# A change to a kernel

A Trainium2 kernel in Tile for eight cores. Each change is traced through the code before it is run; then its result is given, and at the end why.

## The inputs

From the reference program:

~~~python
D_MODEL = 2048
BATCH = 1
SEQ = 256
DEPTH = 1
SG_GROUPS = 8
SG_GROUP_DIM = 128
SG_WIDTH = SG_GROUPS * SG_GROUP_DIM
SG_CHUNK = 128
N_HEADS = 8
N_KV_HEADS = 2
HEAD_DIM = 128
Q_PER_KV = N_HEADS // N_KV_HEADS
Q_WIDTH = N_HEADS * HEAD_DIM
KV_WIDTH = N_KV_HEADS * HEAD_DIM
WINDOW = 128
BLOCK = 128
ROPE_THETA = 500000.0
ROT_DIM = HEAD_DIM // 4
N_BRANCHES = 2
D_FF = 5632
CONV_WIDTH = 3
EPS = 1e-6
MASK_VALUE = -1e30
IN_WIDTH = 2 * SG_WIDTH + Q_WIDTH + 2 * KV_WIDTH + N_BRANCHES * D_MODEL
kernel_name = "hybrid_sgmlp_swa_sink_convffn_block"
_drawn_inputs = setup_float32
def setup_float32(seed: int = 0) -> dict:
    key = jax.random.key(0)
    ks = jax.random.split(key, 20)
    f32 = jnp.float32
    def nrm(k, shape, scale):
        return jax.random.normal(k, shape, f32) * scale
    def gain(k, n):
        return 1.0 + 0.05 * jax.random.normal(k, (DEPTH, n), f32)
    return {
        "x": nrm(ks[0], (BATCH, SEQ, D_MODEL), 1.0),
        "norm_mix_pre": gain(ks[1], D_MODEL),
        "w_in": nrm(ks[2], (DEPTH, D_MODEL, IN_WIDTH), D_MODEL ** -0.5),
        "sg_ln_g": gain(ks[3], SG_WIDTH),
        "sg_ln_b": nrm(ks[4], (DEPTH, SG_WIDTH), 0.02),
        "sg_w": nrm(ks[5], (DEPTH, SG_GROUPS, SG_CHUNK, SG_CHUNK), SG_CHUNK ** -0.5),
        "sg_b": 1.0 + nrm(ks[6], (DEPTH, SG_GROUPS, SG_CHUNK), 0.05),
        "attn_sink": nrm(ks[7], (DEPTH, N_HEADS), 1.0),
        "w_branch_a": nrm(ks[8], (DEPTH, SG_WIDTH, D_MODEL), SG_WIDTH ** -0.5),
        "w_branch_b": nrm(ks[9], (DEPTH, Q_WIDTH, D_MODEL), Q_WIDTH ** -0.5),
        "w_out": nrm(ks[10], (DEPTH, D_MODEL, D_MODEL), D_MODEL ** -0.5),
        "norm_mix_post": gain(ks[11], D_MODEL),
        "norm_ffn_pre": gain(ks[12], D_MODEL),
        "w_up": nrm(ks[13], (DEPTH, D_MODEL, 2 * D_FF), D_MODEL ** -0.5),
        "conv_w": nrm(ks[14], (DEPTH, CONV_WIDTH, 2 * D_FF), CONV_WIDTH ** -0.5),
        "conv_b": nrm(ks[15], (DEPTH, 2 * D_FF), 0.01),
        "w_down": nrm(ks[16], (DEPTH, D_FF, D_MODEL), D_FF ** -0.5),
        "norm_ffn_post": gain(ks[17], D_MODEL),
    }
def setup_float32(seed=0):
    import zlib
    import numpy as np
    out = dict(_drawn_inputs(seed))
    spreads = {}
    factors = {'sg_ln_b': 5.192, 'attn_sink': 42.656, 'conv_b': 6.996}
    for name, (base, spread) in spreads.items():
        noise = np.random.default_rng([zlib.crc32(name.encode()), seed]).standard_normal(out[name].shape)
        drawn = base * np.exp(spread * noise) if base else spread * noise
        out[name] = __import__('jax').numpy.asarray(drawn.astype(out[name].dtype))
    for name, factor in factors.items():
        out[name] = (out[name] * factor).astype(out[name].dtype)
    return out
def setup_inputs():
    return {k: jnp.asarray(v).astype(jnp.bfloat16) for k, v in setup_float32(0).items()}
~~~

## The kernel

This version passes the check below. Lines that stand in the diff are not repeated here, as marked.

~~~python
import numpy as np
import ml_dtypes
from concourse import mybir
import concourse.bass as bass
ALL = ("core_a", "core_b", "hbm")
BF = mybir.dt.bfloat16
F32 = mybir.dt.float32
AF = mybir.ActivationFunctionType
OP = mybir.AluOpType
AX = mybir.AxisListType
ET = mybir.EngineType
P = 128
D = 2048
KD = 16
FF = 5632
FC = 704
EPS = 1e-6
SC = float(128 ** -0.5)
def input_shard_spec():
    return {
        "sg_ln_g": (None, ALL),
        "sg_ln_b": (None, ALL),
        "sg_w": (None, ALL, None, None),
        "sg_b": (None, ALL, None),
        "attn_sink": (None, ALL),
        "w_branch_a": (None, None, ALL),
        "w_branch_b": (None, None, ALL),
        "w_out": (None, None, ALL),
        "norm_mix_post": (None, ALL),
        "w_down": (None, None, ALL),
        "norm_ffn_post": (None, ALL),
    }
def _tables():
    pos = np.arange(256, dtype=np.float32)
    inv = np.float32(500000.0) ** (-np.arange(0, 32, 2, dtype=np.float32) / np.float32(32))
    ang = pos[:, None] * inv[None, :].astype(np.float32)
    cos, sin = np.cos(ang), np.sin(ang)
    rot = np.concatenate([cos, cos, -sin, sin], 1)
    one = np.concatenate([np.ones((256, 32)), np.zeros((256, 32))], 1)
    rope = np.zeros((8, 128, 2, 2, 64), np.float32)
    for c in range(8):
        for j, t in enumerate((rot, rot if c in (0, 2) else one)):
            rope[c, :, :, j, :] = t.reshape(2, 128, 64).transpose(1, 0, 2)
    i = np.arange(128)
    m0 = np.where(i[None, :] > i[:, None], -1e30, 0.0)
    m1 = np.where(i[None, :] < i[:, None], -1e30, 0.0)
    cb = np.concatenate([np.eye(128), m0, m1], 1).astype(ml_dtypes.bfloat16)
    return np.ascontiguousarray(cb), np.ascontiguousarray(rope.reshape(8, 128, 256))
def kernel(tc, ins, outs):
    nc = tc.nc
    cb_np, rope_np = _tables()
    cb_d = nc.inline_tensor(cb_np, name="const_b")
    rope_d = nc.inline_tensor(rope_np, name="const_rope")
    with (
        tc.sbuf_pool(name="sb", bufs=1) as sb,
        tc.psum_pool(name="ps", bufs=1) as psp,
        nc.allow_non_contiguous_dma(reason="column slices"),
        tc.manual_schedule(engines={ET.PE, ET.DVE, ET.Activation, ET.Pool, ET.SP}),
    ):
        _emit(tc, nc, sb, psp, ins, outs, cb_d, rope_d)
def _emit(tc, nc, sb, psp, ins, outs, cb_d, rope_d):
    V, A, G, T, S = nc.vector, nc.scalar, nc.gpsimd, nc.tensor, nc.sync
    ds = bass.ds
    def st(shape, dt, name, tag=None):
        return sb.tile(shape, dt, name=name, tag=tag or name)
    PA = [psp.tile([P, 512], F32, name=f"PA{i}") for i in range(4)]
    PB = [psp.tile([P, 512], F32, name=f"PB{i}") for i in range(4)]
    x_r = ins["x"][0].rearrange("(t p) d -> p t d", p=P)
    cb = st([P, 384], BF, "cb")
# ... lines 70 to 76 stand in the diff
    G.dma_start(out=va[0:16, :], in_=ins["norm_mix_pre"][0].rearrange("(r c) -> r c", c=P))
    G.dma_start(out=va[16:32, :], in_=ins["norm_ffn_pre"][0].rearrange("(r c) -> r c", c=P))
    ident, mask0, mask1 = cb[:, 0:128], cb[:, 128:256], cb[:, 256:384]
    ps_ = S.partition_id()
    pg = G.partition_id()
    pv = V.partition_id()
    warm = st([1, 2], F32, "warm")
    V.memset(warm[:], 0.0)
    A.activation(warm[:], warm[:], AF.Gelu_apprx_tanh)
    onesb = st([P, P], BF, "onesb")
    V.memset(onesb[:], 1.0)
    onesf = st([P, P], F32, "onesf")
    V.memset(onesf[:], 1.0)
    mhalf = st([P, 2], F32, "mhalf")
    V.memset(mhalf[:], -0.5)
    cD = st([P, 2], BF, "cD")
    V.memset(cD[:, 0:1], 1.0 / D)
    V.memset(cD[:, 1:2], 2.0 / D)
    recent = []
    def load(out, in_, depth=4):
        b = S.dma_start(out=out, in_=in_)
        if len(recent) >= depth:
            tc.add_manual_dep(b.ins, recent[-depth].ins.name, mybir.DependencyInfo(mybir.DependencyClass.Sync, mybir.DependencyReason.DATA), reason="load depth")
        recent.append(b)
    wkv = st([P, KD, 64], BF, "wkv")
    wv = st([P, KD, P], BF, "wv")
    wq = st([P, KD, P], BF, "wq")
    lng = st([P, 2, P], BF, "lng")
    sgw = st([P, P], BF, "sgw")
    wu = st([P, KD, P], BF, "wu")
    wg = [st([P, KD, 256], BF, f"wg{b}") for b in range(2)]
    wbr = [st([P, 8, 256], BF, f"wbr{b}") for b in range(2)]
    wo = st([P, KD, 256], BF, "wo")
    g3b = st([P, 256], BF, "g3b")
    win_r = ins["w_in"][0].rearrange("(k p) c -> p k c", p=P)
    wup_r = ins["w_up"][0].rearrange("(k p) c -> p k c", p=P)
    quarters = [slice(j * 4, j * 4 + 4) for j in range(4)]
    for ks in (slice(0, 8), slice(8, 16)):
        load(wkv[:, ks, :], win_r[:, ks, ds(ps_ * 64 + 3072, 64)])
    for ks in quarters:
# ... lines 117 to 138 stand in the diff
            load(wupA[:, ks, g_, :], wup_r[:, ks, ds(ps_ * FC + g_ * FF, 256)], 3)
    wupB0 = st([P, 4, 2, 448], BF, "wupB0", "xt")
    wupB1 = st([P, 12, 2, 448], BF, "wupB1")
    def wB(k, g_, c):
        return wupB0[:, k, g_, c] if k < 4 else wupB1[:, k - 4, g_, c]
    def load_wupB():
# ... lines 145 to 151 stand in the diff
    sinkb = st([P, 1], BF, "sinkb")
    vb = st([8, P], BF, "vb")
    vx = st([5, 2, 4, P], BF, "vx")
    G.dma_start(out=vb[0:2, :], in_=ins["norm_mix_post"][0].rearrange("(r c) -> r c", c=P))
    G.dma_start(out=vb[2:4, :], in_=ins["norm_ffn_pre"][0, ds(pg * 256, 256)].rearrange("(r c) -> r c", c=P))
    for gv_, off in ((0, 0), (1, FF)):
        G.dma_start(out=vx[:, gv_, 0:3, :], in_=ins["conv_w"][0, :, ds(pg * FC + off, 640)].rearrange("j (r c) -> r j c", c=P))
        G.dma_start(out=vx[:, gv_, 3, :], in_=ins["conv_b"][0, ds(pg * FC + off, 640)].rearrange("(r c) -> r c", c=P))
        G.dma_start(out=vb[4:7, gv_ * 64:gv_ * 64 + 64], in_=ins["conv_w"][0, :, ds(pg * FC + (off + 640), 64)])
        G.dma_start(out=vb[7:8, gv_ * 64:gv_ * 64 + 64], in_=ins["conv_b"][0:1, ds(pg * FC + (off + 640), 64)])
    A.dma_start(out=sgb[:], in_=ins["sg_b"][0])
    A.dma_start(out=sinkb[:], in_=ins["attn_sink"][0:1, 0:1].partition_broadcast(P))
    flat = "p r t c -> p r (t c)"
# ... lines 165 to 180 stand in the diff
            sem = next(sems)
            inc = cc.remote_dma_broadcast_einops(dst, src, remote_sem=sem, repeat=pat)
            cc.wait_inc(sem, inc, acquire=[dst])
        def rsq(out, in_):
            G.tensor_tensor(out, in_, mhalf[0:in_.shape[0], 0:in_.shape[1]], OP.pow)
        def rowbc(dst_ps, r_col, name):
            dg = st([P, P], F32, name, "dg" + name[-1])
            V.tensor_scalar(dg[:], identf[:], r_col, None, OP.mult)
            return lambda: T.matmul(dst_ps, onesf[:], dg[:], start=True, stop=True)
        sx4 = st([P, 2, 2], F32, "sx4")
        jk = [st([P, 2, 2, 256], F32, "jka"), st([P, 2, 2, 256], F32, "jkb")]
        for c in range(2):
            for t in range(2):
                A.activation(jk[t][:].rearrange("p a b c -> p (a b c)").bitcast(BF)[:, c * 1024:(c + 1) * 1024], xt[:, t, c * 1024:(c + 1) * 1024], AF.Square, accum_out=sx4[:, t, c:c + 1])
        gps = PB[3][:, 0:16].bitcast(BF)
        T.transpose(gps, va[:], ident[0:32, 0:32])
        gc = st([P, 32], F32, "gc")
        V.tensor_copy(gc[:], gps)
        g0c, g2c = gc[:, 0:16], gc[:, 16:32]
        identf = st([P, P], F32, "identf")
        V.tensor_copy(identf[:], ident)
        hT = st([P, KD, 256], BF, "hT")
        xg2 = st([P, KD, 256], BF, "xg2")
        sx = st([P, 2], F32, "sx")
        mx = st([P, 2], F32, "mx")
        rx = st([P, 2], F32, "rx")
        xps = []
        for q in range(4):
            xp = PA[q][:].bitcast(BF).rearrange("p (k c) -> p k c", k=4)
            xps.append(xp)
            for k in range(4):
                for t in range(2):
                    kk = q * 4 + k
                    T.transpose(xp[:, k, t * 128:(t + 1) * 128], xt[:, t, kk * 128:(kk + 1) * 128], ident)
            for k in range(4):
                V.tensor_scalar(hT[:, q * 4 + k, :], xp[:, k, :], g0c[:, q * 4 + k:q * 4 + k + 1], None, OP.mult)
            if q < 2:
                for k in range(4):
                    A.mul(xg2[:, q * 4 + k, :], xp[:, k, :], g2c[:, q * 4 + k:q * 4 + k + 1])
        V.tensor_tensor(sx[:], sx4[:, :, 0], sx4[:, :, 1], OP.add)
        V.tensor_scalar(mx[:], sx[:], 1.0 / D, EPS, OP.mult, OP.add)
        rsq(rx[:], mx[:])
        rxb = rx[:].unsqueeze(2)
        kvp = PB[0][:, 0:128].rearrange("p (t c) -> p t c", t=2)
        for t in range(2):
            for k in range(KD):
                T.matmul(kvp[:, t, :], hT[:, k, t * 128:(t + 1) * 128], wkv[:, k, :], start=(k == 0), stop=(k == KD - 1))
        xo = st([P, 2, 256], BF, "xo")
        V.tensor_copy(xo[:], xt[:, :, ds(pv * 256, 256)])
        load_wupB()
        t1 = st([P, 2, 2, 32], F32, "t1")
        t2 = st([P, 2, 2, 32], F32, "t2")
        kvs = st([P, 2, 64], BF, "kvs")
        qb = st([P, 2, P], BF, "qb")
        V.tensor_tensor(rtab[:], rtab[:], rx[:].unsqueeze(2).unsqueeze(3).to_broadcast([P, 2, 2, 64]), OP.mult)
        V.tensor_tensor(t1[:, :, 1, :], kvp[:, :, 0:32], rtab[:, :, 1, 0:32], OP.mult)
        V.tensor_tensor(t2[:, :, 1, 0:16], kvp[:, :, 16:32], rtab[:, :, 1, 32:48], OP.mult)
        V.tensor_tensor(t2[:, :, 1, 16:32], kvp[:, :, 0:16], rtab[:, :, 1, 48:64], OP.mult)
        V.tensor_tensor(kvs[:, :, 32:64], kvp[:, :, 32:64], rxb.to_broadcast([P, 2, 32]), OP.mult)
        V.tensor_tensor(kvs[:, :, 0:32], t1[:, :, 1, :], t2[:, :, 1, :], OP.add)
        ag(rk[:], kvs[:], "R p t f -> S p R t f")
        rb = [rowbc(PB[3][:, 128 + t * 128:256 + t * 128], rx[:, t:t + 1], f"dgx{t}") for t in range(2)]
        for q in range(2, 4):
            for k in range(4):
                V.tensor_scalar(xg2[:, q * 4 + k, :], xps[q][:, k, :], g2c[:, q * 4 + k:q * 4 + k + 1], None, OP.mult)
        vp = [PB[1 + t][:, 0:128] for t in range(2)]
        for k in range(KD):
            for t in range(2):
                T.matmul(vp[t], hT[:, k, t * 128:(t + 1) * 128], wv[:, k, :], start=(k == 0), stop=(k == KD - 1))
        for f in rb:
            f()
        rbc = st([P, 256], F32, "rbc")
        gv = st([P, 2, P], F32, "gv")
        lst = st([P, 2, 2], F32, "lst")
        junk = st([P, 256], BF, "junk")
        for t in range(2):
            A.activation(gv[:, t, :], vp[t], AF.Gelu_apprx_tanh, scale=rx[:, t:t + 1], accum_out=lst[:, t, 0:1])
        for t in range(2):
            A.activation(junk[:, 0:128], gv[:, t, :], AF.Square, accum_out=lst[:, t, 1:2])
        A.activation(warm[:], mhalf[0:1, :], AF.Exp)
        ag(rs[:], lst[:], "R p t f -> S p R t f")
        qp = [PA[t][:, 0:128] for t in range(2)]
        for k in range(KD):
            for t in range(2):
                T.matmul(qp[t], hT[:, k, t * 128:(t + 1) * 128], wq[:, k, :], start=(k == 0), stop=(k == KD - 1))
        kq = st([P, 2, 2, 64], BF, "kq")
        vv = st([P, 2, 2, 64], BF, "vv")
        hb = (pv // 4) * 2
        V.tensor_copy(kq[:].rearrange("p t r c -> p r t c"), rk[:, ds(hb, 2), :, :])
        V.tensor_copy(vv[:].rearrange("p t r c -> p r t c"), rk[:, ds(hb + 4, 2), :, :])
        V.tensor_copy(rbc[:], PB[3][:, 128:384])
        kTp = PB[0][:, 128:256].bitcast(BF)
        for t in range(2):
            T.transpose(kTp[:, t * 128:(t + 1) * 128], kq[:, t].rearrange("p r c -> p (r c)"), ident)
        for t in range(2):
            V.tensor_tensor(t1[:, t, 0, :], qp[t][:, 0:32], rtab[:, t, 0, 0:32], OP.mult)
            V.tensor_tensor(t2[:, t, 0, 0:16], qp[t][:, 16:32], rtab[:, t, 0, 32:48], OP.mult)
            V.tensor_tensor(t2[:, t, 0, 16:32], qp[t][:, 0:16], rtab[:, t, 0, 48:64], OP.mult)
            V.tensor_scalar(qb[:, t, 32:128], qp[t][:, 32:128], rx[:, t:t + 1], None, OP.mult)
        V.tensor_tensor(qb[:, :, 0:32], t1[:, :, 0, :], t2[:, :, 0, :], OP.add)
# ... lines 281 to 287 stand in the diff
                T.transpose(xoT[:, dt, t * 128:(t + 1) * 128], xo[:, t, dt * 128:(dt + 1) * 128], ident)
        vps = PB[2][:, 320:352].bitcast(BF)
        T.transpose(vps[:, 0:8], vb[:], ident[0:8, 0:8])
        for i in range(8):
            T.transpose(vps[:, 8 + i * 6:13 + i * 6], vx[:, i // 4, i % 4, :], ident[0:5, 0:5])
        gb = [[PA[2], PA[3]], [PB[1], PB[2]]]
        gmm = [(b, dt, k) for b in range(2) for k in range(KD) for dt in range(2)]
        def gates(n):
            for _ in range(n):
                b, dt, k = gmm.pop(0)
                T.matmul(gb[b][dt][:, 0:256], wg[b][:, k, dt * 128:(dt + 1) * 128], hT[:, k, :], start=(k == 0), stop=(k == KD - 1))
        gates(8)
        qTp = PB[3][:, 0:128].bitcast(BF)
        for t in range(2):
            T.transpose(qTp[:, t * 128:(t + 1) * 128], qb[:, t, :], ident)
        gates(4)
        qT = st([P, 256], BF, "qT")
        V.tensor_copy(qT[:], qTp)
        sp = PB[1][:].rearrange("p (h c) -> p h c", h=2)
        for h in range(2):
            T.matmul(sp[:, h, :], qT[:, h * 128:(h + 1) * 128], kT[:], start=True, stop=False)
            T.matmul(sp[:, h, (1 - h) * 128:(2 - h) * 128], ident, mask0 if h == 0 else mask1, start=False, stop=True)
        gates(20)
        pu = PA[0][:, 0:256]
# ... lines 312 to 317 stand in the diff
        V.tensor_scalar(sinkf[:, 1:2], sinkb[:], -1.0, None, OP.mult)
        rm = st([P, 2], F32, "rm")
        V.tensor_reduce(rm[:], sp, AX.X, OP.max)
        nm = st([P, 2], F32, "nm")
        V.tensor_scalar(nm[:], rm[:], -SC, sinkf[:, 1:2], OP.mult, OP.min)
        es = st([P, 2], F32, "es")
        V.tensor_scalar(es[:], nm[:], sinkf[:, 0:1], None, OP.add)
        pr = st([P, 2, 256], BF, "pr")
        dn = st([P, 2], F32, "dn")
        for h in range(2):
            A.activation(pr[:, h, :], sp[:, h, :], AF.Exp, bias=nm[:, h:h + 1], scale=SC, accum_out=dn[:, h:h + 1])
        ee = st([P, 2], F32, "ee")
        A.activation(ee[:], es[:], AF.Exp)
        wT = st([P, P], BF, "wT")
        A.copy(wT[:], wTp)
        ln = st([P, 2, 2], F32, "ln")
        V.tensor_reduce(ln[:], rs[:].rearrange("p r t s -> p t s r"), AX.X, OP.add)
        V.tensor_scalar(ln[:], ln[:], 1.0 / 1024, None, OP.mult)
        mu2 = st([P, 2], F32, "mu2")
        V.tensor_tensor(mu2[:], ln[:, :, 0], ln[:, :, 0], OP.mult)
        var = st([P, 2], F32, "var")
# ... lines 339 to 344 stand in the diff
        V.tensor_copy(vc[:, 8:56].rearrange("p (a b) -> p a b", b=6)[:, :, 0:5], vps[:, 8:56].rearrange("p (a b) -> p a b", b=6)[:, :, 0:5])
        g1o, g2o = vc[:, 0:2], vc[:, 2:4]
        g12 = st([P, 2], F32, "g12")
# ... lines 348 to 357 stand in the diff
                T.transpose(pTp[:, h, kt, :], pr[:, h, kt * 128:(kt + 1) * 128], ident)
        upass(range(8, 16))
        pTs = st([P, 2, 2, P], BF, "pTs")
        vn = st([P, 2, P], BF, "vn")
        V.tensor_scalar(vn[:, 0, :], gv[:, 0, :], ln[:, 0, 0:1], rl[:, 0:1], OP.subtract, OP.mult)
        V.tensor_copy(pTs[:, 0], pTp[:, 0])
        A.copy(pTs[:, 1], pTp[:, 1])
        bp = PA[1][:, 0:256].rearrange("p (h c) -> p h c", h=2)
        for h in range(2):
            for kt in range(2):
                T.matmul(bp[:, h, :], vv[:, kt].rearrange("p r c -> p (r c)"), pTs[:, h, kt, :], start=(kt == 0), stop=(kt == 1))
        gates(8)
        V.tensor_scalar(vn[:, 1, :], gv[:, 1, :], ln[:, 1, 0:1], rl[:, 1:2], OP.subtract, OP.mult)
# ... lines 371 to 377 stand in the diff
        V.tensor_tensor(zu[:], pu, rbc[:], OP.mult)
        A.activation(uT[:], zu[:], AF.Gelu_apprx_tanh)
        vz = PB[0][:, 0:256].rearrange("p (t c) -> p t c", t=2)
        for t in range(2):
            T.matmul(vz[:, t, :], vn[:, t, :], wT[:], start=True, stop=False)
            T.matmul(vz[:, t, :], onesb[0:1, :], sgb[:], start=False, stop=True)
        gates(24)
        aT = st([P, 256], BF, "aT")
        V.tensor_tensor(aT[:], vz.rearrange("p t c -> p (t c)"), uT[:], OP.mult)
        ag(aTa[:], aT[:])
        th = []
        zgt = st([P, 2, 2, 256], F32, "zgt", "jkb")
        for b in range(2):
            for dt in range(2):
                V.tensor_tensor(zgt[:, b, dt], gb[b][dt][:, 0:256], rbc[:], OP.mult)
            th_ = st([P, 2, 256], BF, f"th{b}")
# ... lines 394 to 404 stand in the diff
        for h in range(2):
            hs = slice(h * 128, (h + 1) * 128)
            for dt in range(2):
                for b, src in ((1, bTa), (0, aTa)):
                    p_ = brb[b][dt][:, hs]
                    for r in range(8):
                        T.matmul(p_, wbr[b][:, r, dt * 128:(dt + 1) * 128], src[:, r, hs], start=(r == 0), stop=(r == 7))
                    V.scalar_tensor_tensor(gbt[:, h, b, dt, :], th[b][:, dt, hs], 1.0, p_, OP.add, OP.mult)
                V.tensor_tensor(m[h][:, dt, :], gbt[:, h, 0, dt, :], gbt[:, h, 1, dt, :], OP.add)
                ag(ma[h][:, :, dt, :], m[h][:, dt, :])
        yb = [[PA[2][:, 0:128], PA[3][:, 0:128]], [PB[1][:, 0:128], PB[2][:, 0:128]]]
        spq = [PB[0][:, 0:4], PB[3][:, 0:4]]
        ss = [st([P, 4], F32, f"ss{h}") for h in range(2)]
        q1 = [st([P, 2, P], BF, f"q1{h}", f"m{h}") for h in range(2)]
        q2 = [st([P, 2, P], BF, f"q2{h}") for h in range(2)]
        q3 = [st([P, 2, P], BF, f"q3{h}") for h in range(2)]
        y1 = [st([P, 2, P], BF, f"y1{h}") for h in range(2)]
        y2 = [st([P, 2, P], BF, f"y2{h}") for h in range(2)]
        sr = [st([P, 4], F32, f"sr{h}") for h in range(2)]
        m1 = [st([P, 1], F32, f"m1{h}") for h in range(2)]
        r1 = [st([P, 1], F32, f"r1{h}") for h in range(2)]
        e1 = [st([P, 1], F32, f"e1{h}") for h in range(2)]
        r2 = [st([P, 1], F32, f"r2{h}") for h in range(2)]
        r1b = [st([P, P], BF, f"r1b{h}") for h in range(2)]
# ... lines 429 to 446 stand in the diff
            ag(sa[h][:], ss[h][:, 0:1])
            ag(yav[h].rearrange("p r (t c) -> p r t c", t=2), y2[h][:], "R p t f -> S p R t f")
        def y_second(h):
            for dt in range(2):
                A.activation(q3[h][:, dt, :], yb[h][dt], AF.Square, scale=g1o[:, dt:dt + 1])
                V.tensor_tensor(q2[h][:, dt, :], yb[h][dt], xg1[:, dt, h * 128:(h + 1) * 128], OP.mult)
            for dt in range(2):
                A.mul(y1[h][:, dt, :], yb[h][dt], g1o[:, dt:dt + 1])
# ... lines 455 to 472 stand in the diff
            V.scalar_tensor_tensor(e1[h][:], sr[h][:, 2:3], r1[h][:], sr[h][:, 1:2], OP.mult, OP.add)
            V.tensor_scalar(e1[h][:], e1[h][:], r1[h][:], mx[:, h:h + 1], OP.mult, OP.add)
            rsq(r2[h][:], e1[h][:])
        def row2d(h):
            return rowbc(rp2[h], r2[h][:], f"dg2{h}")
        def row2c(h):
            V.tensor_copy(r2b[:, h * 128:(h + 1) * 128], rp2[h])
        wout(0, 0)
        wout(0, 1)
        y_first(0)
        y_send(0)
        wout(1, 0)
# ... lines 485 to 503 stand in the diff
        up3 = st([P, 3, 258], BF, "up3")
        for u_ in (up1[:].rearrange("p a b c -> p (a b) c"), up2[:].rearrange("p a b c -> p (a b) c"), up3[:]):
            G.memset(u_[:, :, 0:1], 0.0)
            G.memset(u_[:, :, 257:258], 0.0)
        def wcol(gv_, j, i):
            o = 4 + j if i == 5 else 8 + (gv_ * 4 + j) * 6 + i
            return vc[:, o:o + 1]
        def conv(dst, src, gv_, i, lo, n):
            A.activation(dst, src[:, lo + 1:lo + 1 + n], AF.Identity, bias=wcol(gv_, 3, i), scale=wcol(gv_, 1, i))
            V.scalar_tensor_tensor(dst, src[:, lo:lo + n], wcol(gv_, 0, i), dst, OP.mult, OP.add)
            V.scalar_tensor_tensor(dst, src[:, lo + 2:lo + 2 + n], wcol(gv_, 2, i), dst, OP.mult, OP.add)
        def glu2(up, i0, lo, n, name, dst):
            cv = st([P, 2, 2, 256], BF, name + "c", "cv")
            for gv_ in range(2):
                for j in range(2):
                    conv(cv[:, gv_, j, 0:n], up[:, gv_, j, :], gv_, i0 + j, lo, n)
            gl = st([P, 2, 256], BF, name + "g", "gl")
            A.activation(gl[:, :, 0:n], cv[:, 0, :, 0:n], AF.Gelu_apprx_tanh)
            ac = st([P, 2, 256], BF, name + "a")
            V.tensor_tensor(ac[:, :, 0:n], gl[:, :, 0:n], cv[:, 1, :, 0:n], OP.mult)
            ag(dst[:, :, :, lo:lo + n], ac[:, :, 0:n], "R p i f -> S p R i f")
        wmix = st([P, KD, P], BF, "wmix", "wbr0")
        bank1 = [PA, PB]
        def block1(h, extra):
            for k in range(KD):
                for j in range(4):
                    T.matmul(bank1[h][j][:, 0:128], wupA[:, k, j // 2, (j % 2) * 128:(j % 2) * 128 + 128], mvt[:, h, k, :], start=(k == 0), stop=(k == KD - 1))
                if k in extra:
                    extra[k]()
# ... lines 533 to 568 stand in the diff
                for dt in range(2):
# ... lines 570 to 576 stand in the diff
            T.matmul(bank1[1][2][:, 0:256], wmix[:, k, :], mva[k], start=(k == 0), stop=(k == KD - 1))
            if k == 8:
                residual()
        for j in range(3):
            V.tensor_tensor(up3[:, j, 1:257], bank1[1][j][:, 0:256], r2b[:], OP.mult)
        cv3 = st([P, 3, 256], BF, "cv3")
        for j in range(3):
            conv(cv3[:, j, :], up3[:, j, :], j % 2, 5 if j == 2 else 4, 0, 256)
        gl3 = st([P, 2, 256], BF, "gl3")
        ac3 = st([P, 2, 256], BF, "ac3")
        A.activation(gl3[:, 0, :], cv3[:, 0, :], AF.Gelu_apprx_tanh)
        V.tensor_tensor(ac3[:, 0, :], gl3[:, 0, :], cv3[:, 1, :], OP.mult)
# ... lines 589 to 625 stand in the diff
~~~

## The check

Each version is built for the chip and then run in the instruction-level simulator with its race detector on. The run must end, and the outputs must be finite and agree with the reference within bounds. A version can fail by a data race, a semaphore race, a deadlock, NaN or inf, wrong values, a read of memory that it has not written, or a refusal by the build. The simulator fills memory that was never written with NaN and refuses most reads of bytes that still belong to an earlier tile. Tile gives a tile its slot at its first write; tiles of one tag take their slots in the order in which the code first writes them, while other ready work may be reordered; a deadlock over slots is found when the kernel is built.

## Change 1, to the kernel above

~~~diff
--- before.py
+++ after.py
@@ -70,7 +70,7 @@
     xt = st([P, 2, D], BF, "xt")
     va = st([32, P], BF, "va")
     S.dma_start(out=xt[:, :, 0:512], in_=x_r[:, :, 0:512])
-    A.dma_start(out=cb[:], in_=cb_d[:, :])
+    A.dma_start(out=cb[:, 0:128], in_=cb_d[:, 0:128])
     S.dma_start(out=xt[:, :, 512:1024], in_=x_r[:, :, 512:1024])
     A.dma_start(out=xt[:, :, 1024:1536], in_=x_r[:, :, 1024:1536])
     S.dma_start(out=xt[:, :, 1536:2048], in_=x_r[:, :, 1536:2048])
@@ -117,22 +117,23 @@
         load(wv[:, ks, :], win_r[:, ks, ds(ps_ * 128 + 1024, 128)])
     for ks in quarters:
         load(wq[:, ks, :], win_r[:, ks, ds(ps_ * 128 + 2048, 128)])
-    def load_wg(b):
-        for ks in quarters:
+    def load_wg(b, qs=quarters):
+        for ks in qs:
             load(wg[b][:, ks, :], win_r[:, ks, ds(ps_ * 256 + (3584 + 2048 * b), 256)])
-    load(sgw[:], ins["sg_w"][0, 0])
-    load_wg(0)
+    load_wg(0, quarters[:2])
+    load(sgw[:], ins["sg_w"][0, 0], 6)
+    load(cb[:, 128:384], cb_d[:, 128:384], 6)
+    load_wg(0, quarters[2:])
     for ks in quarters:
         load(wu[:, ks, :], win_r[:, ks, ds(ps_ * 128, 128)])
-    load(lng[:, 0, :], ins["sg_ln_g"][0:1, :].partition_broadcast(P))
-    load(lng[:, 1, :], ins["sg_ln_b"][0:1, :].partition_broadcast(P))
+    load(lng[:, 0, :], ins["sg_ln_g"][0:1, :].partition_broadcast(P), 6)
+    load(lng[:, 1, :], ins["sg_ln_b"][0:1, :].partition_broadcast(P), 6)
     load_wg(1)
     for b, n in ((1, "w_branch_b"), (0, "w_branch_a")):
         for ks in quarters[:2]:
             load(wbr[b][:, ks, :], ins[n][0].rearrange("(k p) c -> p k c", p=P)[:, ks, :])
     for ks in quarters:
-        load(wo[:, ks, :], ins["w_out"][0].rearrange("(k p) c -> p k c", p=P)[:, ks, :])
-    load(g3b[:], ins["norm_ffn_post"][0:1, :].partition_broadcast(P))
+        load(wo[:, ks, :], ins["w_out"][0].rearrange("(k p) c -> p k c", p=P)[:, ks, :], 3)
     wupA = st([P, KD, 2, 256], BF, "wupA")
     for ks in quarters:
         for g_ in range(2):
@@ -145,7 +146,7 @@
         for k0 in range(0, 16, 2):
             for g_ in range(2):
                 o = wupB0[:, k0:k0 + 2, g_, :] if k0 < 4 else wupB1[:, k0 - 4:k0 - 2, g_, :]
-                load(o, wup_r[:, k0:k0 + 2, ds(ps_ * FC + (256 + g_ * FF), 448)], 3)
+                load(o, wup_r[:, k0:k0 + 2, ds(ps_ * FC + (256 + g_ * FF), 448)], 3 if k0 < 4 else 4)
     rtab = st([P, 2, 2, 64], F32, "rtab")
     G.dma_start(out=rtab[:].rearrange("p a b c -> p (a b c)"), in_=rope_d[ds(pg, 1), :, :].rearrange("o p c -> (o p) c"))
     sgb = st([1, P], BF, "sgb")
@@ -165,16 +166,17 @@
     rk = st([P, 8, 2, 64], BF, "rk")
     rs = st([P, 8, 2, 2], F32, "rs")
     aTa = st([P, 8, 256], BF, "aTa")
-    bTa = st([P, 8, 256], BF, "bTa")
+    bTx = st([P, 9, 256], BF, "bTx")
+    bTa = bTx[:, 0:8, :]
     ma = [st([P, 8, 2, P], BF, f"ma{h}") for h in range(2)]
-    yaf = [st([P, 8, 129], F32, f"ya{h}") for h in range(2)]
+    yaf = [st([P, 8, 131], F32, f"ya{h}") for h in range(2)]
     sa = [st([P, 8, 1], F32, f"sa{h}") for h in range(2)]
     sbb = [st([P, 8, 2], F32, f"sbb{h}") for h in range(2)]
     acta1 = st([P, 8, 2, 256], BF, "acta1")
     acta2 = st([P, 8, 2, 256], BF, "acta2")
     yav = [t[:].bitcast(BF)[:, :, 0:256] for t in yaf]
     x2a = [m[:].rearrange(flat) for m in ma]
-    shared = [t[:] for t in [rk, rs, aTa, bTa, *ma, *yaf, *sa, *sbb, acta1, acta2]]
+    shared = [t[:] for t in [rk, rs, aTa, bTx, *ma, *yaf, *sa, *sbb, acta1, acta2]]
     with tc.collective(replica_groups=[list(range(8))], shared_outs=shared, sems=26) as cc:
         sems = iter(cc.sems)
         def ag(dst, src, pat="R p f -> S p R f"):
@@ -281,7 +283,6 @@
         kT = st([P, 256], BF, "kT")
         V.tensor_copy(kT[:], kTp)
         wTp = PB[2][:, 0:64].bitcast(BF)
-        T.transpose(wTp, sgw[:], ident)
         xoT = PB[2][:, 64:320].bitcast(BF).rearrange("p (d c) -> p d c", d=2)
         for dt in range(2):
             for t in range(2):
@@ -312,6 +313,7 @@
         def upass(ks):
             for k in ks:
                 T.matmul(pu, wu[:, k, :], hT[:, k, :], start=(k == 0), stop=(k == KD - 1))
+        T.transpose(wTp, sgw[:], ident)
         upass(range(8))
         sinkf = st([P, 2], F32, "sinkf")
         V.tensor_copy(sinkf[:, 0:1], sinkb[:])
@@ -339,6 +341,10 @@
         V.scalar_tensor_tensor(var[:], ln[:, :, 1], EPS, mu2[:], OP.add, OP.subtract)
         rl = st([P, 2], F32, "rl")
         rsq(rl[:], var[:])
+        V.tensor_tensor(dn[:], dn[:], ee[:], OP.add)
+        V.reciprocal(dn[:], dn[:])
+        for h in range(2):
+            V.tensor_scalar(pr[:, h, :], pr[:, h, :], dn[:, h:h + 1], None, OP.mult)
         vc = st([P, 56], F32, "vc")
         V.memset(vc[:], 0.0)
         V.tensor_copy(vc[:, 0:8], vps[:, 0:8])
@@ -348,10 +354,6 @@
         V.tensor_tensor(g12[:], g1o, g2o, OP.mult)
         xg1 = st([P, 2, 256], BF, "xg1")
         V.tensor_tensor(xg1[:], xoT, g1o.unsqueeze(2).to_broadcast([P, 2, 256]), OP.mult)
-        V.tensor_tensor(dn[:], dn[:], ee[:], OP.add)
-        V.reciprocal(dn[:], dn[:])
-        for h in range(2):
-            V.tensor_scalar(pr[:, h, :], pr[:, h, :], dn[:, h:h + 1], None, OP.mult)
         pTp = PB[3][:, 128:384].bitcast(BF).rearrange("p (h k c) -> p h k c", h=2, k=2)
         for h in range(2):
             for kt in range(2):
@@ -371,7 +373,7 @@
         V.tensor_tensor(vn[:], vn[:], lng[:, 0:1, :].to_broadcast([P, 2, P]), OP.mult)
         bT = st([P, 256], BF, "bT")
         V.tensor_copy(bT[:], bp.rearrange("p h c -> p (h c)"))
-        ag(bTa[:], bT[:])
+        ag(bTa, bT[:])
         V.tensor_tensor(vn[:], vn[:], lng[:, 1:2, :].to_broadcast([P, 2, P]), OP.add)
         zu = st([P, 256], F32, "zu")
         uT = st([P, 256], BF, "uT")
@@ -394,11 +396,13 @@
             A.activation(th_[:], zgt[:, b], AF.Tanh, scale=0.5)
             th.append(th_)
         wdt = [st([P, 3, 5, 256], BF, "wd0", "wg0"), st([P, 3, 5, 256], BF, "wd1", "wg1"), st([P, 1, 5, 256], BF, "wd2", "wv"), st([P, 1, 5, 256], BF, "wd3", "wq")]
-        wdh = st([P, 8, 256], BF, "wdh", "wu")
+        wdh = st([P, 4, 256], BF, "wdh", "wu")
         wds = [wdt[0][:, 0], wdt[0][:, 1], wdt[0][:, 2], wdt[1][:, 0], wdt[1][:, 1], wdt[1][:, 2], wdt[2][:, 0], wdt[3][:, 0]]
         for r in range(8):
             load(wds[r], ins["w_down"][0, r * FC:r * FC + 640, :].rearrange("(i p) c -> p i c", p=P))
-        load(wdh[64:128], ins["w_down"][0].rearrange("(r q) c -> q r c", q=FC)[640:704])
+        for u in range(2):
+            load(wdh[u * 64:u * 64 + 64], ins["w_down"][0].rearrange("(j u q) c -> u q j c", u=2, q=FC)[u, 640:704])
+        load(g3b[:], ins["norm_ffn_post"][0:1, :].partition_broadcast(P))
         gbt = st([P, 2, 2, 2, P], F32, "gbt", "jka")
         brb = [[PA[1], PB[3]], [PA[0], PB[0]]]
         m = [st([P, 2, P], BF, f"m{h}") for h in range(2)]
@@ -429,18 +433,27 @@
         r2b = st([P, 256], F32, "r2b")
         mvt = st([P, 2, KD, P], BF, "mvt", "hT")
         rpb = [PB[0][:, 128:256], PB[3][:, 128:256]]
-        rp2 = [PB[3][:, 256:384], PA[0][:, 256:384]]
+        rp2 = [PA[0][:, 256:384], PB[0][:, 256:384]]
+        spr = [PB[0][:, 0:4], PA[1][:, 256:260]]
         def wout(h, half, n=0):
             for dt in range(2):
                 for r in range(8):
                     T.matmul(yb[h][dt], wo[:, 2 * r + half, dt * 128:(dt + 1) * 128], ma[h][:, r, half, :], start=(half == 0 and r == 0), stop=(half == 1 and r == 7))
         def ysum(h, j, q, c):
+            sp_ = spr[h] if j else spq[h]
             for dt in range(2):
-                T.matmul(spq[h][:, j:j + 1], q[:, dt, :], cD[:, c:c + 1], start=(dt == 0), stop=(dt == 1))
+                T.matmul(sp_[:, j:j + 1], q[:, dt, :], cD[:, c:c + 1], start=(dt == 0), stop=(dt == 1))
         def y_first(h):
             for dt in range(2):
                 A.activation(q1[h][:, dt, :], yb[h][dt], AF.Square)
-                V.tensor_scalar(y2[h][:, dt, :], yb[h][dt], g12[:, dt:dt + 1], None, OP.mult)
+                if h == 0:
+                    V.tensor_scalar(y2[h][:, dt, :], yb[h][dt], g12[:, dt:dt + 1], None, OP.mult)
+            if h == 1:
+                for dt in range(2):
+                    A.mul(y2[h][:, dt, :], yb[h][dt], g12[:, dt:dt + 1])
+        def keep_warm(n):
+            for _ in range(n):
+                T.matmul(PA[1][:, 256:384], onesb[:], onesb[:], start=True, stop=True)
         def y_send(h):
             ysum(h, 0, q1[h], 0)
             V.tensor_scalar(ss[h][:, 0:1], spq[h][:, 0:1], 4 * EPS / 8, None, OP.add)
@@ -455,18 +468,20 @@
         def send_s(h):
             ysum(h, 1, q2[h], 1)
             ysum(h, 2, q3[h], 0)
-            V.tensor_copy(ss[h][:, 1:3], spq[h][:, 1:3])
+            V.tensor_copy(ss[h][:, 1:3], spr[h][:, 1:3])
             ag(sbb[h][:], ss[h][:, 1:3])
         def row1(h):
             V.tensor_reduce(m1[h][:], sa[h][:].rearrange("p r s -> p s r"), AX.X, OP.add)
             rsq(r1[h][:], m1[h][:])
         def row1b(h):
             return rowbc(rpb[h], r1[h][:], f"dg1{h}")
-        def mvs(h, cs):
-            for r0, n in [(2 * c + j, 1) for c in cs for j in range(2)] if cs == (0,) else [(2 * c, 2) for c in cs]:
-                ks = slice(r0 * 2, (r0 + n) * 2)
+        def mv_a(h, gs):
+            for r0, n in gs:
                 yv = yav[h][:, r0:r0 + n, :].rearrange("p r (t c) -> p r t c", t=2)
-                V.tensor_tensor(mvt[:, h, ks, :].rearrange("p (r t) c -> p r t c", t=2), yv, r1b[h][:].unsqueeze(1).unsqueeze(2).to_broadcast([P, n, 2, P]), OP.mult)
+                V.tensor_tensor(mvt[:, h, 2 * r0:2 * (r0 + n), :].rearrange("p (r t) c -> p r t c", t=2), yv, r1b[h][:].unsqueeze(1).unsqueeze(2).to_broadcast([P, n, 2, P]), OP.mult)
+        def mv_b(h, gs):
+            for r0, n in gs:
+                ks = slice(2 * r0, 2 * (r0 + n))
                 V.tensor_tensor(mvt[:, h, ks, :], mvt[:, h, ks, :], xg2[:, ks, h * 128:(h + 1) * 128], OP.add)
         def row2(h):
             V.tensor_reduce(sr[h][:, 1:3], sbb[h][:].rearrange("p r s -> p s r"), AX.X, OP.add)
@@ -485,19 +500,24 @@
         y_second(0)
         wout(1, 1)
         y_first(1)
+        row1(0)
         y_send(1)
-        row1(0)
+        keep_warm(6)
         send_s(0)
         f0 = row1b(0)
         f0()
+        keep_warm(7)
         V.tensor_copy(r1b[0][:], rpb[0])
-        mvs(0, (0,))
-        mvs(0, (1,))
+        g1_, g2_, g3_ = ((0, 1), (1, 1)), ((2, 2), (4, 2)), ((6, 2),)
+        mv_a(0, g1_)
+        mv_b(0, g1_)
+        mv_a(0, g2_)
         row1(1)
-        mvs(0, (2,))
+        mv_b(0, g2_)
         f1 = row1b(1)
-        mvs(0, (3,))
+        mv_a(0, g3_)
         y_second(1)
+        mv_b(0, g3_)
         row2(0)
         up1 = st([P, 2, 2, 258], BF, "up1")
         up2 = st([P, 2, 2, 258], BF, "up2")
@@ -533,36 +553,41 @@
         def mid0():
             f1()
             V.tensor_copy(r1b[1][:], rpb[1])
-            mvs(1, (0,))
+            mv_a(1, g1_)
+            mv_b(1, g1_)
+            mv_a(1, g2_)
+            mv_b(1, g2_)
+        block1(0, {6: mid0})
+        f2 = row2d(0)
         def mid1():
-            f2 = row2d(0)
-            mvs(1, (1,))
             f2()
             send_s(1)
+            mv_a(1, g3_)
             row2c(0)
-            mvs(1, (2, 3))
-        block1(0, {6: mid0, 13: mid1})
-        for j in range(4):
-            V.tensor_tensor(up1[:, j // 2, j % 2, 1:129], bank1[0][j][:, 0:128], r2b[:, 0:128], OP.mult)
-        row2(1)
-        f3 = row2d(1)
-        block1(1, {12: f3})
-        row2c(1)
+            mv_b(1, g3_)
+            for j in range(4):
+                V.tensor_tensor(up1[:, j // 2, j % 2, 1:129], bank1[0][j][:, 0:128], r2b[:, 0:128], OP.mult)
+        block1(1, {3: mid1})
         for g_ in range(2):
             G.tensor_copy(wmix[:, 0:4, g_ * 64:g_ * 64 + 64], wupB0[:, :, g_, 384:448])
             G.tensor_copy(wmix[:, 4:16, g_ * 64:g_ * 64 + 64], wupB1[:, :, g_, 384:448])
         glu2(up1[:], 0, 0, 127, "b1h0", acta1[:])
-        for j in range(4):
-            V.tensor_tensor(up1[:, j // 2, j % 2, 129:257], bank1[1][j][:, 0:128], r2b[:, 128:256], OP.mult)
-        glu2(up1[:], 0, 127, 129, "b1h1", acta1[:])
+        row2(1)
+        f3 = row2d(1)
         mva = [mvt[:, :, k, :] for k in range(KD)]
         for k in range(KD):
             for j in range(2):
                 for g_ in range(2):
                     T.matmul(bank1[0][g_ * 2 + j][:, 0:256], wB(k, g_, slice(j * 128, (j + 1) * 128)), mva[k], start=(k == 0), stop=(k == KD - 1))
-        for j in range(4):
+            if k == 5:
+                f3()
+                row2c(1)
+                for j in range(4):
+                    V.tensor_tensor(up1[:, j // 2, j % 2, 129:257], bank1[1][j][:, 0:128], r2b[:, 128:256], OP.mult)
+                glu2(up1[:], 0, 127, 129, "b1h1", acta1[:])
+        for j in (0, 2, 1, 3):
             V.tensor_tensor(up2[:, j // 2, j % 2, 1:257], bank1[0][j][:, 0:256], r2b[:], OP.mult)
-        glu2(up2[:], 2, 0, 256, "c2", acta2[:])
+        x2s = []
         def residual():
             for h in range(2):
                 xp2 = PA[1 + h][:, 256:384].bitcast(BF)
@@ -570,7 +595,7 @@
                     T.transpose(xp2[:, dt * 128:(dt + 1) * 128], y1[h][:, dt, :], ident)
                 x2 = st([P, 256], BF, f"x2{h}")
                 V.scalar_tensor_tensor(x2[:], xp2, r1[h][:], xo[:, h, :], OP.mult, OP.add)
-                ag(x2a[h], x2[:])
+                x2s.append(x2)
         for k in range(KD):
             for g_ in range(2):
                 T.matmul(bank1[1][g_][:, 0:256], wB(k, g_, slice(256, 384)), mva[k], start=(k == 0), stop=(k == KD - 1))
@@ -589,37 +614,49 @@
         ag(aTa[:], ac3[:, 0, :])
         A.activation(gl3[64:128, 1, :], cv3[0:64, 2, :], AF.Gelu_apprx_tanh)
         V.tensor_tensor(ac3[64:128, 1, :], gl3[64:128, 1, :], cv3[64:128, 2, :], OP.mult)
-        ag(bTa[64:128], ac3[64:128, 1, :])
-        fp = [PB[3][:, 0:256], PA[0][:, 0:256]]
-        for h in range(2):
-            hs = slice(h * 128, (h + 1) * 128)
-            for i in range(4):
-                for r in range(8):
-                    T.matmul(fp[h], (acta1, acta2)[i // 2][:, r, i % 2, hs], wds[r][:, i, :], start=(i == 0 and r == 0), stop=False)
+        V.tensor_tensor(ac3[0:64, 1, :], gl3[64:128, 1, :], cv3[64:128, 2, :], OP.mult)
+        ag(bTx[64:128, 0:8, :], ac3[64:128, 1, :])
+        ag(bTx[0:64, 1:9, :], ac3[0:64, 1, :])
+        for h in range(2):
+            ag(x2a[h], x2s[h][:])
+        fp = [[PA[0][:, 0:256]], [PA[1][:, 0:128], PA[2][:, 0:128]]]
+        cols = [[slice(0, 256)], [slice(0, 128), slice(128, 256)]]
         ob = st([P, 2, 8, 256], BF, "ob", "xg2")
-        fgs = [st([P, 129], F32, f"fgs{h}") for h in range(2)]
-        def fin(h):
-            V.tensor_tensor(fgs[h][:].bitcast(BF)[:, 0:256], fp[h], g3b[:], OP.mult)
-            A.activation(junk[:], fp[h], AF.Square, accum_out=fgs[h][:, 128:129])
-            ag(yaf[h][:], fgs[h][:])
+        fgs = [st([P, 131], F32, f"fgs{h}") for h in range(2)]
+        G.memset(fgs[0][:, 129:130], 0.0)
+        for h in range(2):
+            G.memset(fgs[h][:, 130:131], EPS / 8)
+        def fin(h, d):
+            V.tensor_tensor(fgs[h][:].bitcast(BF)[:, cols[h][d]], fp[h][d], g3b[:, cols[h][d]], OP.mult)
+            A.activation(junk[:, cols[h][d]], fp[h][d], AF.Square, scale=float(D ** -0.5), accum_out=fgs[h][:, 128 + d:129 + d])
         def fin2(h):
             f_ = st([P, 1], F32, f"fs{h}")
-            V.tensor_reduce(f_[:], yaf[h][:, :, 128:129].rearrange("p r s -> p s r"), AX.X, OP.add)
-            V.tensor_scalar(f_[:], f_[:], 1.0 / D, EPS, OP.mult, OP.add)
+            V.tensor_reduce(f_[:], yaf[h][:, :, 128:131], AX.XY, OP.add)
             r3 = st([P, 1], F32, f"r3{h}")
             rsq(r3[:], f_[:])
-            V.scalar_tensor_tensor(ob[:, h, 0:4, :], yav[h][:, 0:4, :], r3[:], x2a[h][:, 0:4, :], OP.mult, OP.add)
-            S.dma_start(out=outs[0][0, h * 128:(h + 1) * 128, 0:1024], in_=ob[:, h, 0:4, :].rearrange("p r c -> p (r c)"))
-            tmp = st([P, 4, 256], BF, f"tmp{h}", "cv")
-            A.activation(tmp[:], yav[h][:, 4:8, :], AF.Identity, scale=r3[:])
-            V.tensor_tensor(ob[:, h, 4:8, :], tmp[:], x2a[h][:, 4:8, :], OP.add)
-            S.dma_start(out=outs[0][0, h * 128:(h + 1) * 128, 1024:2048], in_=ob[:, h, 4:8, :].rearrange("p r c -> p (r c)"))
+            p = [(ob[:, h, 2 * i:2 * i + 2, :], yav[h][:, 2 * i:2 * i + 2, :], x2a[h][:, 2 * i:2 * i + 2, :]) for i in range(4)]
+            for i in range(2):
+                A.activation(p[2 + i][0], p[2 + i][1], AF.Identity, scale=r3[:])
+            for i in range(2):
+                V.tensor_scalar(p[i][0], p[i][1], r3[:], None, OP.mult)
+            for i in range(4):
+                V.tensor_tensor(p[i][0], p[i][0], p[i][2], OP.add)
+                if i % 2:
+                    S.dma_start(out=outs[0][0, h * 128:(h + 1) * 128, (i - 1) * 512:(i + 1) * 512], in_=ob[:, h, 2 * i - 2:2 * i + 2, :].rearrange("p r c -> p (r c)"))
+        for i in range(4):
+            for h in range(2):
+                hs = slice(h * 128, (h + 1) * 128)
+                for r in range(8):
+                    for d, p_ in enumerate(fp[h]):
+                        T.matmul(p_, (acta1, acta2)[i // 2][:, r, i % 2, hs], wds[r][:, i, cols[h][d]], start=(i == 0 and r == 0), stop=False)
         for h in range(2):
             hs = slice(h * 128, (h + 1) * 128)
-            for r in range(8):
-                T.matmul(fp[h], aTa[:, r, hs], wds[r][:, 4, :], start=False, stop=False)
-            for r in range(8):
-                T.matmul(fp[h], bTa[64:128, r, hs], wdh[64:128, r, :], start=False, stop=(r == 7))
-            fin(h)
+            for d, p_ in enumerate(fp[h]):
+                for r in range(8):
+                    T.matmul(p_, aTa[:, r, hs], wds[r][:, 4, cols[h][d]], start=False, stop=False)
+                for j in range(4):
+                    T.matmul(p_, bTx[:, 2 * j + 1, hs], wdh[:, j, cols[h][d]], start=False, stop=(j == 3))
+                fin(h, d)
+            ag(yaf[h][:], fgs[h][:])
         for h in range(2):
             fin2(h)
~~~

### Trace

1. Hunks in order.
 - cb split: identity on the A queue, masks by `load`.
 - `load_wg(b, qs)`: sgw, the masks, lng, wo and g3b change order or depth.
 - `load_wupB`: depth 3 or 4.
 - `bTx` [P,9,256] replaces bTa; `yaf` has 131 columns; the shared list follows.
 - The sgw transpose (wTp, PB2 0:64) moves before `upass(range(8))`.
 - The dn and pr lines move up.
 - `ag(bTa, bT[:])` uses the view.
 - `wdh` becomes [P,4,256] (tag wu), with two loads; g3b loads here.
 - rp2 becomes PA0/PB0, `spr` is PB0/PA1; y2 of h=1 on A; `keep_warm` writes PA1 256:384.
 - `mvs` splits into `mv_a`/`mv_b`; row1(0) moves before y_send(1).
 - Block1, mid0, mid1, row2 and the glu2 calls are reshuffled.
 - residual collects `x2s`; the sends come later.
 - The tail: half-row pairing, fp in PA0/PA1/PA2, three statistic columns, a new output path.

2. Masks. ident is `cb[:, 0:128]`, loaded on A; mask0 and mask1 are columns 128:384, loaded by `load(cb[:, 128:384], cb_d[:, 128:384], 6)`. The two pieces cover all 384 columns. The mask matmuls after qT come later and Tile orders them on that load.

3. sgw transpose. Does it disturb an open group in PB2? gates run 8, 4, 20 = 32 before it, which exhausts b=0 (16 k times 2 dt, banks PA2 and PA3). PB2 belongs to b=1, which begins later. wTp is read by `A.copy(wT[:], wTp)` after the write, and xoT and vps occupy other columns whose data a flag clear leaves intact. No group is lost.

4. dn move. `ee` and both `pr` halves are produced by A before the new place, and pTp transposes still follow the scaling. Order holds.

5. bTx slots. `ag(bTx[64:128, 0:8, :], ac3[64:128, 1, :])` puts rank r at slot r in the upper half; `ag(bTx[0:64, 1:9, :], ac3[0:64, 1, :])` puts rank r at slot r+1 in the lower half. The consumer reads slot 2j+1. For j=0, slot 1 has rank 0 below and rank 1 above; for j=3, slot 7 has rank 6 below and rank 7 above. wdh[u*64+q, j] is row (2j+u)*704+640+q, so u=0 pairs with rank 2j. The match is exact, and all slots read are written. The new product into ac3[0:64,1] has both SBUF inputs at partition 64, the same quadrant, so the VectorE hang condition of the Trainium skill ("VectorE: DVE Perf Modes") is not met.

6. PSUM banks. send_s(1) now writes PA1 columns 257 and 258 during block1(1), which accumulates in PB0..PB3. PA1 0:128 holds the finished block1(0) result. A start flag clears bits, not data (the Trainium skill, "PSUM — Partial Sum Buffer"), so mid1 still reads sound values. f2 writes PA0 256:384, also finished. f3 at k==5 writes PB0 256:384 while PA0..PA3 accumulate; PB0 0:128 is complete. The old rp2[0] in PB3 would have cleared an open group; the new one does not.

7. Diagonals. Tag dg0 goes dgx0, dg10, dg20; dg10 is read by f0 before dg20 is written after block1(0). Tag dg1 goes dgx1, dg11, dg21; f1 runs in mid0, and dg21 is written later. No cycle over those slots appears.

8. mv split. Groups (0,1),(1,1),(2,2),(4,2),(6,2) cover r=0..7, hence k=0..15. For h=1, mid0 at k=6 of block1(0) covers r 0..5, k 0..11; mid1 at k=3 of block1(1) covers k 12..15, written before T reads k=12. All of mvt is written in code order before its read.

9. up1. Columns 1:129 are written in mid1; b1h0 with lo=0, n=127 reads up to column 128. Columns 129:257 are written at k==5, then b1h1 reads 127..257, the last being the memset column. acta1 columns 0:127 and 127:256 are both sent.

10. up2 and acta2. up2 is written: `for j in (0, 2, 1, 3): V.tensor_tensor(up2[...], bank1[0][j][:, 0:256], r2b[:], OP.mult)`. Who now sends acta2? The call `glu2(up2[:], 2, 0, 256, "c2", acta2[:])` is removed, and `x2s = []` stands in its place. Is it added elsewhere? The added glu2 calls are only `glu2(up1[:], 0, 127, 129, "b1h1", acta1[:])`, with b1h0 kept as context. The residual hunk keeps its length (7 to 7). Old lines 577 to 588 are printed in full from the wmix matmul to the ac3 product: twelve lines, with no glu2. The tail hunk sends aTa, both bTx halves, x2a and yaf only. Nothing writes acta2, locally or from a peer, since every core runs this same code.

11. Reader of acta2. The down projection runs `(acta1, acta2)[i // 2][:, r, i % 2, hs]`. Trips i=0 and i=1 read acta1 halves; i=2, h=0, r=0 reads acta2[:, 0, 0, 0:128] as the stationary operand, and i=3 reads the other half. These are unconditional. acta2 has its own tag and is declared in `shared`, but no earlier tile's live bytes make it valid. The first such matmul therefore reads never-written bytes, filled with NaN.

12. Remaining places. Semaphores: rk, rs, bTa, aTa (4), ma 4, sa 2, yav 2, sbb 2, acta1 2, aTa and bTx 3, x2a 2, yaf 2 give 23 of 26, so `next(sems)` does not run out. fgs columns 128, 129 and 130 are all written for both h (memset zero for h=0's 129), and the XY reduction sums 24 numbers with 8 times EPS/8. fp[0] and the two fp[1] halves lie in three banks, so their start flags do not clear one another.

13. Weighing. Banks, diagonals, pairing and statistics close. The removed send of acta2 leaves an input of half of the first four down-projection slices without any writer, on every schedule and core. The forecast is an uninitialised read at trip i=2, met before any NaN could be judged in the output; a NaN report or a build complaint over a tile with no writer is the alternative form.

Verdict before the run: it reads memory that it has not written, or goes out of bounds (chance of passing: 3 in 100).

### Result

The version read memory that it had not written, or went out of bounds.

~~~text
concourse.bass_interp.WorkerFailure: Worker process crashed during simulation: 2 (exit code 1), 3 (exit code 1), 4 (exit code 1), 5 (exit code 1), 6 (exit code 1), 7 (exit code 1), 8 (exit code 1)
Worker 2 raised RuntimeError: Attempt to read data for sbuf tensor acta2_226 (id: 47) accessed memory that's uninitialized
(The other workers' errors are in this exception's `raised`, and on stderr.)
~~~

## Trying a fix

Steps 10 and 11 hold the fault: Worker 2's unwritten `acta2_226` is the tile whose only producer, `glu2(up2[:], 2, 0, 256, "c2", acta2[:])`, the change deleted. A repair has to restore that call; directly after the `up2` loop its inputs are complete and its send precedes the later ones.

~~~diff
--- before.py
+++ after.py
@@ -588,4 +588,5 @@
         for j in (0, 2, 1, 3):
             V.tensor_tensor(up2[:, j // 2, j % 2, 1:257], bank1[0][j][:, 0:256], r2b[:], OP.mult)
+        glu2(up2[:], 2, 0, 256, "c2", acta2[:])
         x2s = []
         def residual():
~~~

With the call back, every core sends both halves of `acta2` over all 256 columns, and the matmuls at i=2 and i=3 wait for them. The sends use 24 of 26 semaphores. Tags `cv` and `gl` take one more tile each, in code order, and `c2a` needs 1 KiB per partition, as before the change. What remains open is a wrong value or race in the rewritten tail, which the crash hid; the traced banks and slots speak against one. Chance of passing: 90 in 100.

The patched version passed the check.

The pass confirms that the missing send was the fault: with `acta2` gathered again, the simulator accepts the whole rewritten tail, which the crash had kept from being judged; the patched version was not run on a chip. The patch cures the fault, gives up nothing that the change set out to do, and adds no order beyond that of the restored call. The call could also stand just behind `x2s = []`, still ahead of the matmuls that read the buffer.

## Why change 1 failed

The rule comes from the stated check: a version can fail by a read of memory that it has not written. Declaring a buffer in `shared` writes nothing into it. Before the change, the gather inside `glu2` protected the down projection.

The output on a chip would be harmed (not run): by the code, two of the five and a half 128-row slices that each rank contributes would be multiplied from whatever SBUF held.

The trace in hindsight. The forecast was right, by the real cause. Step 10 decided it, and step 11 followed it to the read. Recounted: 32 gates before the moved transpose, 23 gathers against 26 semaphores (24 in the patched version), 24 summed statistics. The pass of the patched version closes, for the simulator, the doubts over the `bTx` pairing, the moved PSUM banks and the diagonals. Step 13's alternatives, a NaN report or a build complaint, were guesses; the result was the uninitialised read.

To carry over. When a change reorders or moves calls that fill gathered buffers, list each buffer's writers after the change and match them to every later read, since one dropped producer call leaves its reader in place.
